# A change to a kernel

A Trainium2 kernel in Tile. Each change is traced through the code before it is run; then its result is given, and at the end why.

## The inputs

From the reference program:

~~~python
D_MODEL = 1024
BATCH = 1
SEQ = 256
DEPTH = 1
N_META = 16
BLOCK = 128
WINDOW = 128
ATTN_PAD = BLOCK - N_META
ATTN_WIDTH = D_MODEL // 2
HEAD_DIM = 64
N_Q_HEADS = ATTN_WIDTH // HEAD_DIM
N_KV_HEADS = 2
GQA = N_Q_HEADS // N_KV_HEADS
KV_WIDTH = N_KV_HEADS * HEAD_DIM
SSM_WIDTH = D_MODEL - ATTN_WIDTH
SSM_CH = 16
SSM_GROUPS = SSM_WIDTH // SSM_CH
SSM_STATE = 64
DT_MIN = 0.001
DT_MAX = 0.1
IN_WIDTH = ATTN_WIDTH + 2 * KV_WIDTH + SSM_WIDTH
PEER_HEADS = 8
PEER_N_KEYS = 128
PEER_EXPERTS = PEER_N_KEYS * PEER_N_KEYS
PEER_TOPK = 16
PEER_DK = 256
PEER_HALF = PEER_DK // 2
PEER_CHUNK = 256
NORM_EPS = 1e-6
MASK_VALUE = -1e30
DEPTH_2 = 2
A_HEADS = D_MODEL // (2 * HEAD_DIM)
B_HEADS = D_MODEL // (4 * HEAD_DIM)
C_HEADS = D_MODEL // (2 * HEAD_DIM)
D_HEADS = D_MODEL // (2 * HEAD_DIM)
D_KV_HEADS = D_HEADS // 4
A_W = A_HEADS * HEAD_DIM
B_W = B_HEADS * 2 * HEAD_DIM
C_W = C_HEADS * HEAD_DIM
D_W = D_HEADS * HEAD_DIM
D_KV_W = D_KV_HEADS * HEAD_DIM
MOBA_TOPK = 3
def setup_inputs(seed=0):
    out = dict(first_inputs(seed))
    for name, value in second_inputs(seed + 1).items():
        if name != "x":
            out[name + "_2"] = value
    return out
def setup_inputs(seed=0):
    import zlib
    import numpy as np
    out = dict(_drawn_inputs(seed))
    spreads = {}
    factors = {'q_norm_g': 3.518,
     'k_norm_g': 3.047,
     'attn_sinks': 38.056,
     'ssm_a_re': 8.0,
     'ssm_glu_b': 5.324,
     'attn_out_g': 3.241,
     'ssm_out_g': 3.164,
     'norm2_g': 3.062,
     'qkn_e_2': 6.618,
     'lam_e_2': 3.998,
     'subln_e_2': 4.211,
     'ln_o_2': 3.708,
     'qkn_o_2': 8.0,
     'phi_pe_2': 7.138}
    for name, (base, spread) in spreads.items():
        noise = np.random.default_rng([zlib.crc32(name.encode()), seed]).standard_normal(out[name].shape)
        drawn = base * np.exp(spread * noise) if base else spread * noise
        out[name] = jnp.asarray(drawn.astype(out[name].dtype))
    for name, factor in factors.items():
        out[name] = (out[name] * factor).astype(out[name].dtype)
    return out
~~~

## The kernel

This version passes the check below. Parts that the changes do not touch are left out, as marked.

~~~python
import math
from contextlib import ExitStack
import numpy as np
import concourse.bass as bass
import concourse.tile as tile
from concourse import mybir
import concourse._compat as _compat
def _quiet(msg, *args, **kwargs):
    pass
_compat.warn_once_per_call_stack = _quiet
_compat.log.warn_once_per_call_stack = _quiet
FT = mybir.dt.float32
# ... lines 13 to 16 left out
OP = mybir.AluOpType
AX = mybir.AxisListType
T = 256
L = 272
# ... lines 21 to 27 left out
QPERM = [0, 4, 1, 5, 2, 6, 3, 7]
# ... lines 29 to 31 left out
def _cols(table, spec):
    off = 0
    for name, n in spec:
        table[name] = (off, off + n)
        off += n
    return off
NPKA = _cols(PKA, [("are", 16), ("aim", 16), ("ldt", 16), ("n1g", 8), ("pow", 7)])
NPK1 = _cols(PK1, [("bre", 256), ("bim", 256), ("cre", 256), ("cim", 256), ("dk", 64), ("glub", 4), ("ag", 4), ("sg", 4),
                   ("qg", 1), ("kg", 1), ("sink", 8), ("m0", 144), ("m1", 272)])
# ... lines 41 to 47 stand in the diff
    def __init__(self, nc, wpool, spool, jobs, bufs, ahead):
        self.nc, self.wpool, self.spool, self.bufs, self.ahead = nc, wpool, spool, bufs, ahead
        self.units = []
        for ap, n, eng in jobs:
            for i in range(ap.shape[1]):
                self.units += [(ap[:, i, q * n:(q + 1) * n], n, eng[(2 * i + q) % len(eng)]) for q in range(2)]
        self.loaded = []
# ... lines 55 to 57 left out
        self.more = None
    def widen(self, pool, n):
        self.more = (pool, n, len(self.cut))
        self.ahead += n
    def load(self, upto):
        while len(self.loaded) <= min(upto, len(self.units) - 1):
            ap, n, _ = self.units[len(self.loaded)]
            t = self.wpool.tile([128, 1024], FT, tag="w", name="w")[:, :n]
            self.issued.append(self.nc.sync.dma_start(t, ap))
            self.loaded.append(t)
    def fill(self):
        while len(self.cut) < min(self.taken + 1 + self.ahead, len(self.units)):
# ... lines 70 to 76 left out
            Lo = pool.tile([128, 1024], FR, tag="L", name="Lo")[:, :n]
            self.last = self.nc.scalar.copy(H, self.loaded[u])
            eng.tensor_sub(Lo, self.loaded[u], H.bitcast(FT))
            self.cut.append((H, Lo))
# ... lines 81 to 84 left out
class Flow:
# ... lines 86 to 89 left out
    def later(self, steps, fn):
        self.due.append([steps, fn])
# ... lines 92 to 118 left out
    def spend(self, t):
        while t > 0:
            d = next(self.bg, None)
            if d is None:
# ... lines 123 to 133 left out
SJ = 8
SC = L // SJ
def first_half(c):
    nc, tc, A = c.nc, c.tc, c.A
    V, G = nc.vector, nc.gpsimd
    f = Flow(c)
    with ExitStack() as ctx:
        one = ctx.enter_context(tc.tile_pool(name="b1", bufs=1, reuse_waits="tile"))
        pin = tc.tile_pool(name="b1in", bufs=1, side="right", reuse_waits="tile")
        inp = pin.__enter__()
        pa = one.tile([128, NPKA], FT, name="pka")
# ... lines 145 to 149 left out
        nc.sync.dma_start(c.cstt, A["cst"])
        c.feed.load(1)
        pk = one.tile([128, NPK1], FT, name="pk1")
        nc.sync.dma_start(pk, A["pk1"])
        c.feed.load(4)
        def P1(n):
            if n in PKA:
                a, b = PKA[n]
                return pa[:, a:b]
            a, b = PK1[n]
            return pk[:, a:b]
        x = c.h
        ssm = Ssm(c, one, P1)
# ... lines 163 to 166 left out
        hH = inp.tile([128, 8, L], FR, name="hH")
        hL = inp.tile([128, 8, L], FR, name="hL")
# ... lines 169 to 174 left out
        nc.scalar.activation(mt, mt, AF.Copy, scale=r[:16, 2:3])
        def turn(k):
            p = c.psum("m")
            nc.tensor.transpose(p[:, 0:16], mt[:, k * 128:(k + 1) * 128], c.ident[:16, :16])
            for th in range(2):
                nc.tensor.transpose(p[:, 16 + th * 128:144 + th * 128], xs[th][:, k * 128:(k + 1) * 128], c.ident)
            g = P1("n1g")[:, k:k + 1]
            c.turned = nc.scalar.activation(hH[:, k], p[:, :L], AF.Copy, scale=g)
            c.split = V.scalar_tensor_tensor(hL[:, k], p[:, :L], g, hH[:, k].bitcast(FT), op0=OP.mult, op1=OP.subtract)
# ... lines 184 to 186 left out
        for q in range(4):
            H, Lo = c.feed.take()
            for k2 in range(2):
                k = 2 * q + k2
                for ct in range(4):
                    s = slice(k2 * 512 + ct * 128, k2 * 512 + (ct + 1) * 128)
                    c.mm3(up[ct][:, :L], H[:, s], Lo[:, s], hH[:, k], hL[:, k], k == 0, k == 7)
# ... lines 194 to 200 left out
        vr = one.tile([128, 2, 128], FT, name="vr")
        vb = one.tile([128, 2, 4, 64], FT, name="vb")
        kT = one.tile([128, L], FT, name="kT")
        qT = one.tile([128, 4, T], FT, name="qT")
# ... lines 205 to 292 left out
        def attention():
# ... lines 294 to 297 left out
            with tc.tile_pool(name="b1a", bufs=1, side="right", reuse_waits="tile") as work:
# ... lines 299 to 301 left out
                for th in range(2):
                    nk = 144 + 128 * th
                    S = work.tile([128, 8, L], FT, tag="S", name="S", bufs=2)
                    st = work.tile([128, 4, 8], FT, tag="st", name="st", bufs=2)
                    for h in range(8):
# ... lines 307 to 309 left out
                        V.tensor_tensor_reduce(out=S[:, h, :nk], in0=sp[:, :nk], in1=P1("m1" if th else "m0"), scale=1.0,
                                               scalar=P1("sink")[:, h:h + 1], op0=OP.add, op1=OP.max, accum_out=st[:, 0, h:h + 1])
# ... lines 312 to 314 left out
                    V.tensor_tensor(st[:, 2], P1("sink"), st[:, 1], op=OP.add)
                    nc.scalar.activation(st[:, 2], st[:, 2], AF.Exp)
                    for h in range(8):
                        nc.scalar.activation(S[:, h, :nk], S[:, h, :nk], AF.Exp, bias=st[:, 1, h:h + 1], accum_out=st[:, 3, h:h + 1])
# ... lines 319 to 321 left out
                    nc.scalar.copy(Pm, S[:, :, 0:16])
                    ready.append((S, st, Pm))
                f.mark("exps")
                c.weighed = []
                for th in range(2):
                    S, st, Pm = ready[th]
                    jobs = [(Pm.rearrange("p h m -> p (h m)"), None)]
                    jobs += [(S[:, h, 16 + 128 * kb:144 + 128 * kb], (h, kb)) for h in range(8) for kb in range(th + 1)]
                    o = c.psum("o")
                    prev = None
                    for j0 in list(range(0, len(jobs), 4)) + [None]:
                        nxt = None
                        if j0 is not None:
                            p = c.psum("m")
                            grp = jobs[j0:j0 + 4]
                            for n, (ap, _) in enumerate(grp):
                                c.weighed.append(nc.tensor.transpose(p[:, n * 128:(n + 1) * 128], ap, c.ident))
                            PT = work.tile([128, 512], FT, tag="PT", name="PT", bufs=2)
                            nc.scalar.copy(PT[:, :len(grp) * 128], p[:, :len(grp) * 128])
                            nxt = (grp, PT)
                            yield 109 * len(grp)
                        if prev:
                            for n, (_, hk) in enumerate(prev[0]):
                                lhs = prev[1][:, n * 128:(n + 1) * 128]
                                if hk is None:
# ... lines 347 to 350 left out
                                nc.tensor.matmul(o[:, h * 64:(h + 1) * 64], lhs, vr[:, kb, b:b + 64],
                                                 start=False, stop=True, skip_group_check=True)
                            yield 214 * len(prev[0])
                        prev = nxt
                    V.tensor_tensor(by_head(attn[:, th]), by_head(o), st[:, 3, :, None].to_broadcast([128, 8, 64]), op=OP.mult)
                    nc.scalar.activation(S[:, 0:2].rearrange("p a b -> p (a b)")[:, :512], attn[:, th], AF.Square, accum_out=ass[:, th:th + 1])
# ... lines 357 to 360 left out
                for k in range(4):
                    p = c.psum("m")
                    for th in range(2):
                        nc.tensor.transpose(p[:, th * 128:(th + 1) * 128], attn[:, th, k * 128:(k + 1) * 128], c.ident)
                    nc.scalar.activation(aH[:, k], p[:, :T], AF.Copy, scale=P1("ag")[:, k:k + 1])
                    V.scalar_tensor_tensor(aL[:, k], p[:, :T], P1("ag")[:, k:k + 1], aH[:, k].bitcast(FT), op0=OP.mult, op1=OP.subtract)
                    yield 220
                yield from out_part(aH, aL, ar)
# ... lines 369 to 371 left out
        work = ctx.enter_context(tc.tile_pool(name="b1g", bufs=1, side="right", reuse_waits="tile"))
        zH, zL, zr = ssm_glu(c, work, P1, ssm.zT, res["glu"])
        for _ in out_part(zH, zL, zr, "pm"):
            pass
class Ssm:
    def __init__(self, c, one, P1):
        self.c, self.nc, self.one, self.P1 = c, c.nc, one, P1
        self.V = c.nc.vector
    def temp(self, name, i):
        return self.one.tile([128, 2304], FT, tag="t%d" % i, name=name)
    def product(self, re, im, a, b, t, E=None, behind=None):
# ... lines 383 to 385 left out
        for op in ops if behind is not None else ():
            self.c.after(op, behind)
        E.tensor_tensor(re, re, t[0], op=OP.subtract)
        return E.tensor_tensor(im, im, t[1], op=OP.add)
    def angles(self):
        nc, V, P1, one = self.nc, self.V, self.P1, self.one
        small = lambda n: one.tile([128, 16], FT, name=n)
        dt, self.ar, th = small("dt"), small("ar"), small("th")
        nc.scalar.activation(dt, P1("ldt"), AF.Exp)
        V.tensor_tensor(th, P1("aim"), dt, op=OP.mult)
        V.tensor_tensor(self.ar, P1("are"), dt, op=OP.mult)
        self.mag = one.tile([128, 2, 16], FT, name="mag")
        nc.scalar.activation(self.mag[:, 0], self.ar, AF.Exp)
        nc.scalar.activation(self.mag[:, 1], self.ar, AF.Exp, scale=float(SJ))
        flat = lambda t: t.rearrange("p n j -> p (n j)")
        ang, kk, s2, s1, pc = (one.tile([128, 7, 16], FT, name="pw%d" % i) for i in range(5))
        V.tensor_tensor(ang, th[:, None, :].to_broadcast([128, 7, 16]), P1("pow")[:, :, None].to_broadcast([128, 7, 16]), op=OP.mult)
# ... lines 403 to 405 left out
        V.tensor_scalar(kk, kk, MAGIC_ROUND, None, op0=OP.subtract)
# ... lines 407 to 410 left out
        nc.scalar.activation(s2, ang, AF.Sin, scale=0.5)
        V.tensor_tensor(s2, s2, s2, op=OP.mult)
        V.tensor_scalar(pcf, s2, -2.0, 1.0, op0=OP.mult, op1=OP.add)
    def coefficients(self):
        nc, V, P1, one = self.nc, self.V, self.P1, self.one
        self.A = A = one.tile([128, 2, 16, SJ + 1], FT, name="A")
        t2 = one.tile([128, 2, 16, 4], FT, name="At")
# ... lines 418 to 421 left out
        for n in (1, 2, 4):
            w = lambda z, k: A[:, z, :, k]
            bc = lambda z: A[:, z, :, n:n + 1].to_broadcast([128, 16, n])
            new = slice(n + 1, 2 * n + 1)
            self.product(A[:, 0, :, new], A[:, 1, :, new], [A[:, z, :, 1:n + 1] for z in range(2)], [bc(z) for z in range(2)],
                         [t2[:, z, :, :n] for z in range(2)])
        nr, den, t0, t1, cr, ci = (one.tile([128, 16], FT, name="c%d" % i) for i in range(6))
        ni = A[:, 1, :, 1]
        V.tensor_scalar(nr, A[:, 0, :, 1], -1.0, None, op0=OP.add)
        V.tensor_tensor(den, P1("are"), P1("are"), op=OP.mult)
        V.tensor_tensor(t0, P1("aim"), P1("aim"), op=OP.mult)
        V.tensor_tensor(den, den, t0, op=OP.add)
        V.reciprocal(den, den)
        V.tensor_tensor(t0, nr, P1("are"), op=OP.mult)
        V.tensor_tensor(t1, ni, P1("aim"), op=OP.mult)
        V.tensor_tensor(cr, t0, t1, op=OP.add)
        V.tensor_tensor(cr, cr, den, op=OP.mult)
        V.tensor_tensor(t0, ni, P1("are"), op=OP.mult)
        V.tensor_tensor(t1, nr, P1("aim"), op=OP.mult)
        V.tensor_tensor(ci, t0, t1, op=OP.subtract)
        V.tensor_tensor(ci, ci, den, op=OP.mult)
        self.c12 = cr, ci
    def powers(self):
        nc, c, V, P1, one, A = self.nc, self.c, self.V, self.P1, self.one, self.A
        cr, ci = self.c12
        bre, bim = (P1(n).rearrange("p (j q) -> p j q", j=16) for n in ("bre", "bim"))
        self.pre = one.tile([128, 4096], FT, tag="T", name="pre")
# ... lines 449 to 453 left out
        self.bd = [one.tile([128, 16, 2, 16], FT, name="bd%d" % i) for i in range(2)]
        for z in range(2):
            nc.gpsimd.memset(self.bd[z], 0.0)
            for g in range(2):
                r = slice(64 * g, 64 * g + 64)
                nc.scalar.copy(self.bd[z][r, :, g], bb[z][r])
        shape = [128, 16, SJ, 16]
        cut = lambda t: t[:, :16 * SJ * 16].rearrange("p (j m q) -> p j m q", j=16, m=SJ)
        self.W = [self.temp("W", z) for z in range(2)]
        t = [self.temp("tw", 2 + z) for z in range(2)]
        self.wdone = self.product(cut(self.W[0]), cut(self.W[1]), [A[:, z, :, :SJ, None].to_broadcast(shape) for z in range(2)],
                     [bb[z][:, :, None, :].to_broadcast(shape) for z in range(2)], [cut(x) for x in t])
    def enter(self, up):
        nc, c, one = self.nc, self.c, self.one
        uP = one.tile([128, 4 * L], FT, tag="uP", name="uP").rearrange("p (a j c) -> p a j c", a=4, j=SJ)
        self.U = U = one.tile([128, 32, SC], FT, name="U")
# ... lines 470 to 475 stand in the diff
            self.had = [nc.sync.dma_start(U[16 * m:16 * m + 16], src[:, j])]
    def maps(self):
        nc, c, V, P1, one = self.nc, self.c, self.V, self.P1, self.one
        self.WT = [self.temp("WT", 2 + z)[:, :2048].rearrange("p (j n) -> p j n", j=16) for z in range(2)]
        for z in range(2):
            for i in range(4):
                p = c.psum("m")
                for k in range(4):
                    nc.tensor.transpose(p[:, k * 128:(k + 1) * 128], self.W[z][:, (4 * i + k) * 128:(4 * i + k + 1) * 128], c.ident)
                nc.scalar.copy(self.WT[z][:, 4 * i:4 * i + 4].rearrange("p a b -> p (a b)"), p)
    def tables(self):
        nc, c, V, one = self.nc, self.c, self.V, self.one
        G = nc.gpsimd
        self.R = R = one.tile([128, 2, 16, SC], FT, name="R")
# ... lines 490 to 492 left out
        for i in range(6):
            n = 2 ** i
            k = min(n, SC - n)
            self.product(R[:, 0, :, n:n + k], R[:, 1, :, n:n + k], [R[:, z, :, :k] for z in range(2)],
                         [self.cs[z][:, 1 + i, :, None].to_broadcast([128, 16, k]) for z in range(2)], [t[:, z, :, :k] for z in range(2)], E=G)
        self.mags = one.tile([128, 16, SC], FT, name="mags")
        nc.scalar.copy(self.mags, self.mag[:, 1, :, None].to_broadcast([128, 16, SC]))
        V.memset(self.mags[:, :, 0:1], 0.0)
    def outputs(self):
        nc, c, V, P1, one = self.nc, self.c, self.V, self.P1, self.one
        A = self.A
        shape = [128, 16, SJ + 1, 16]
        self.G = [one.tile(shape, FT, name="G%d" % z) for z in range(2)]
        C = [P1(n).rearrange("p (j q) -> p j q", j=16)[:, :, None, :].to_broadcast(shape) for n in ("cre", "cim")]
        a = [A[:, z, :, :, None].to_broadcast(shape) for z in range(2)]
        t = [self.temp("tg", z).rearrange("p (j m q) -> p j m q", j=16, q=16) for z in range(2)]
        for op in (V.tensor_tensor(self.G[0], C[0], a[0], op=OP.mult), V.tensor_tensor(t[0], C[1], a[1], op=OP.mult)):
            c.after(op, c.kept)
        V.tensor_tensor(self.G[0], self.G[0], t[0], op=OP.subtract)
# ... lines 512 to 521 stand in the diff
            o = p[q:q + 32, (j // 4) * 128:(j // 4) * 128 + 128]
            for z in range(2):
                m = nc.tensor.matmul(o, self.bd[z][:, j].rearrange("p a b -> p (a b)"), self.G[z][:, j, :SJ].rearrange("p a b -> p (a b)"),
                                     start=(z == 0 and j < 4), stop=(z == 1), tile_position=(0, q), skip_group_check=True)
# ... lines 526 to 544 stand in the diff
                p = c.psum("b")
                for j in range(j0, j0 + n):
                    left = nc.tensor.matmul(p[:, (j - j0) * 2 * SC:(j - j0 + 1) * 2 * SC], self.WT[z][:, j],
                                     self.U[:, 2 * j:2 * j + 2].rearrange("p g c -> p (g c)"), start=True, stop=True)
                v = p[:, :n * 2 * SC].rearrange("p (j g c) -> p j g c", j=n, g=2)
                for g in range(2):
                    r = slice(64 * g, 64 * g + 64)
# ... lines 552 to 557 stand in the diff
        m1, m2 = room("m1", 1), room("m2", 2)
        V.tensor_tensor(m1, st, both(0), op=OP.mult)
        V.tensor_tensor(m2, st, both(1), op=OP.mult)
        V.tensor_tensor(m1[:, 0], m1[:, 0], m2[:, 1], op=OP.add)
        V.tensor_tensor(m1[:, 1], m1[:, 1], m2[:, 0], op=OP.subtract)
        yield 2000
        sc = room("sc", 3)
# ... lines 565 to 568 left out
        V.tensor_tensor(m1, sc, both(0), op=OP.mult)
        V.tensor_tensor(m2, sc, both(1), op=OP.mult)
        t = self.temp("S", 2)
        S = [t[:, 1024 * z:1024 * z + 1024].rearrange("p (j g c) -> p j g c", j=16, g=2) for z in range(2)]
        for z in range(2):
            nc.gpsimd.memset(S[z], 0.0)
            for g in range(2):
# ... lines 576 to 582 stand in the diff
                                    zero[:, None, :].to_broadcast([128, 2, 2048]))
        yield 2000
        zc = self.temp("zc", 3)[:, :2048].rearrange("p (h i j q) -> p h i j q", h=2, i=SJ, j=8)
# ... lines 586 to 620 stand in the diff
            c.after(m, self.ylast)
        for k in range(4):
            for co in range(4):
                m = nc.tensor.matmul(acc[co // 2][:, co % 2 * T:co % 2 * T + T], glu()[:, k * 512 + co * 128:k * 512 + (co + 1) * 128], self.zT[:, k],
                                     start=(k == 0 and co % 2 == 0), stop=(k == 3), skip_group_check=True)
                if k == 0:
                    if co % 2:
                        c.after(m, first)
# ... lines 629 to 632 left out
def ssm_glu(c, work, P1, zT, glu):
    nc = c.nc
    V = nc.vector
    hb = work.tile([128, 4], FT, name="hb")
    V.tensor_scalar(hb, P1("glub"), 0.5, None, op0=OP.mult)
# ... lines 638 to 642 left out
    for co in range(4):
        t = work.tile([128, T], FT, tag="y", name="tg", bufs=2)
        nc.scalar.activation(t, glu[co // 2][:, co % 2 * T:co % 2 * T + T], AF.Tanh, bias=hb[:, co:co + 1], scale=0.5)
        cut = lambda x: x.rearrange("p (i c) -> p i c", i=SJ)
        V.scalar_tensor_tensor(z2[:, co].rearrange("p (c i) -> p i c", i=SJ), cut(t), 1.0, cut(zT[:, co]), op0=OP.add, op1=OP.mult)
        nc.scalar.activation(zH[:, co], z2[:, co], AF.Copy, scale=P1("sg")[:, co:co + 1])
        V.scalar_tensor_tensor(zL[:, co], z2[:, co], P1("sg")[:, co:co + 1], zH[:, co].bitcast(FT), op0=OP.mult, op1=OP.subtract)
        sq = work.tile([128, T], FT, tag="sqz", name="sqz", bufs=4)
        V.tensor_tensor(sq, z2[:, co], z2[:, co], op=OP.mult)
        sqs.append(sq)
    for co, sq in enumerate(sqs):
        for th in range(2):
            nc.tensor.matmul(ps[th][:, 0:1], sq[:, th * 128:(th + 1) * 128], c.cst("ones"), start=(co == 0), stop=(co == 3))
# ... lines 656 to 660 left out
    V.tensor_scalar(zh, zr, 0.5, None, op0=OP.mult)
    return zH, zL, zh
def rows_T(c, h, g, xH, xL):
    nc = c.nc
    for k in range(8):
        p = c.psum()
        for th in range(2):
            nc.tensor.transpose(p[:, th * 128:(th + 1) * 128], h[:, th, k * 128:(k + 1) * 128], c.ident)
        nc.scalar.activation(xH[:, k], p[:, :T], AF.Copy, scale=g[:, k:k + 1])
# ... lines 670 to 674 left out
def peer(c, raw, xH, xL, refill):
    nc, tc, A = c.nc, c.tc, c.A
    V, G = nc.vector, nc.gpsimd
    with ExitStack() as ctx:
# ... lines 679 to 681 left out
        at = [NB * T]
# ... lines 683 to 694 left out
        for n in range(4):
            qp = [c.psum() for _ in range(4)]
            for q in range(4):
                H, Lo = c.feed.take()
                for k2 in range(2):
                    k = 2 * q + k2
                    for ct in range(4):
                        s = slice(k2 * 512 + ct * 128, k2 * 512 + ct * 128 + 128)
                        c.mm3(qp[ct][:, :T], H[:, s], Lo[:, s], hH[:, k], hL[:, k], k == 0, k == 7)
                pk.spend(n)
            if n == 1:
                for th in range(2):
                    nc.scalar.activation(h[:, th], h[:, th], AF.Copy, scale=c.hr[:, th:th + 1])
                rows_T(c, h, c.cst("g2"), xH, xL)
            for ct in range(4):
                j = 4 * n + ct
                nc.scalar.copy(qT[j // 8][:, j % 8], qp[ct][:, :T])
# ... lines 712 to 716 left out
        c.sent.append(pw.tile([128, 2, 32], FT, name="sent3", bufs=1))
# ... lines 718 to 721 left out
        for blk in range(NB):
            H, Lo = c.feed.take()
            p = c.psum()
            for k in range(8):
                s = slice(k * 128, k * 128 + 128)
# ... lines 727 to 739 left out
            if not pk.sends and not fetched:
                fetched = True
                for i in range(8):
                    b = slice(16 * i, 16 * i + 16)
                    pk.wait(nc.gpsimd.dma_start(act[:, b, 128:], c.wscr[:, b]).ins, pk.last)
            want = min(128 // GT, -(-(blk + 1 - first) * (128 // GT) // (GATED - first)))
            while len(built) < min(want + 1, 128 // GT):
                built.append(pick(c, pw, len(built), sel, wT))
# ... lines 748 to 753 left out
        pw = ctx.enter_context(tc.tile_pool(name="pv", bufs=3, reuse_waits="tile"))
        def back(blk):
            ga = pw.tile([128, 2, T], FT, tag="ga", name="ga", bufs=4)
            backs.append(nc.sync.dma_start(ga, c.ascr[blk // AB][:, blk % AB:blk % AB + 2]))
# ... lines 758 to 765 left out
        def mm(w, th, last):
            aH, aL, H, Lo, first = w
            s = slice(th * 128, th * 128 + 128)
# ... lines 769 to 772 left out
        for blk in range(NB):
            if blk % 2 == 0:
                ga = raws.pop(0)
                if blk + 4 < NB:
                    raws.append(back(blk + 4))
            H, Lo = c.feed.take()
            src = act[:, blk]
            V.tensor_tensor(src, ga[:, blk % 2], src, op=OP.mult)
# ... lines 781 to 800 left out
    V.max(out=v[:, 0:8], in_=s)
    V.max_index(i[:, 0:8], v[:, 0:8], s)
    V.match_replace(out=tmp, in_to_replace=v[:, 0:8], in_values=s, imm_value=-3.0e38)
    V.max(out=v[:, 8:16], in_=tmp)
# ... lines 805 to 837 left out
        nc, V = c.nc, c.nc.vector
# ... lines 839 to 903 left out
            V.tensor_scalar(self.sent(n).bitcast(U32)[:, 1], self.code[:, 128 + 32 * n:160 + 32 * n], 128.0, c.cst("tok"), op0=OP.mult, op1=OP.add)
# ... lines 905 to 927 left out
    nc, V = c.nc, c.nc.vector
# ... lines 929 to 937 left out
    nc, V = c.nc, c.nc.vector
# ... lines 939 to 960 left out
class Layer(Flow):
# ... lines 962 to 989 left out
    def mm(self, ps, th, k, H, Lo, k2, n, first, last, src=None):
# ... lines 991 to 1013 left out
    def heads(self, t, g, scale, mark):
        c, nc, r = self.c, self.nc, self.r
        V = nc.vector
        def done(ps):
# ... lines 1018 to 1026 left out
            def turn():
                for th in range(2):
# ... lines 1029 to 1031 left out
                    src, dst = p.rearrange("p (k t) -> p k t", k=4), t[:, :, th * 128:(th + 1) * 128]
# ... lines 1033 to 1056 left out
    def mix_T(self, o, g, th):
# ... lines 1058 to 1063 left out
        src, d = p.rearrange("p (k t) -> p k t", k=4), slice(th * 128, th * 128 + 128)
        mH, mL = self.mH[:, 4 * o:4 * o + 4, d], self.mL[:, 4 * o:4 * o + 4, d]
        nc.scalar.activation(mH, src, AF.Copy, scale=g)
        nc.vector.scalar_tensor_tensor(mL, src, g, mH.bitcast(FT), op0=OP.mult, op1=OP.subtract)
        self.mark("mixed%d%d" % (o, th))
    def add(self, ps, n, th, out=None):
# ... lines 1070 to 1101 left out
    def scores(self, th, q, k, bias, off=0, front=None):
        c, nc = self.c, self.nc
        V = nc.vector
        nk = 128 * (th + 1)
        ts = slice(th * 128, th * 128 + 128)
        S = self.pool.tile([128, 8, T], FT, tag="S", name="S", bufs=2)
# ... lines 1108 to 1120 left out
    def last(self, jobs, v, z, have_v, have_z):
# ... lines 1122 to 1127 left out
        for th in range(2):
            S, st = ready[th]
# ... lines 1130 to 1156 left out
    nc, V = c.nc, c.nc.vector
# ... lines 1158 to 1172 left out
def even(c):
    nc, tc, A = c.nc, c.tc, c.A
    V, G = nc.vector, nc.gpsimd
    with tc.tile_pool(name="ev", bufs=1, reuse_waits="tile") as pool:
# ... lines 1177 to 1191 left out
        def fg():
            yield "bk"
            ready = []
            for th in range(2):
                nk = 128 * (th + 1)
                S, st = y.scores(th, half(qb), half(kb_), lambda h: bias_c[:, h | 1])
# ... lines 1198 to 1208 left out
            for th in range(2):
                S, st, inv = ready[th]
# ... lines 1211 to 1231 left out
def odd(c, out):
    nc, tc, A = c.nc, c.tc, c.A
    V, G = nc.vector, nc.gpsimd
    with tc.tile_pool(name="od", bufs=1, reuse_waits="tile") as pool:
# ... lines 1236 to 1253 left out
        def windows(ps):
# ... lines 1255 to 1261 left out
            src = lambda z, th: raw[:, th, 256:384] if z == 0 else kw[:, th, 0]
# ... lines 1263 to 1283 left out
        def fg():
# ... lines 1285 to 1290 left out
            def ahead(i):
# ... lines 1292 to 1300 left out
                S, st = y.scores(th, half(qd), lambda h: k[64 * (h % 2):64 * (h % 2) + 64], lambda h: bias_c[:, QPERM[h]], 16 * (1 - z),
                                 lambda h, p: V.tensor_tensor(sc[:, h], p, bias[:, h], op=OP.add))
                V.tensor_tensor(st[:, 4], st[:, 3], gh(th, 1 + z), op=OP.mult)
                for h in range(8):
                    V.tensor_scalar(S[:, h, :nk], S[:, h, :nk], st[:, 4, h:h + 1], None, op0=OP.mult)
                if z == 0:
                    cmp_weights(y, sc, gh(th, 0))
                ready[i] = S, sc
            yield from compress(y, XS, w1, gg, kT[0], vbd)
# ... lines 1310 to 1313 left out
            for i in range(4):
# ... lines 1315 to 1317 left out
                S, sc = ready[i]
# ... lines 1319 to 1322 left out
                yield from y.weigh(jobs + [(S[:, h, 128 * kb:128 * kb + 128], val[z](h, kb), o[:, h * 64:h * 64 + 64], False)
# ... lines 1324 to 1328 left out
            yield from y.last([(th, half(qc), half(kc), lambda h: bias_c[:, h]) for th in range(2)], vc, zc, "cv", "cz")
# ... lines 1330 to 1334 left out
    V = nc.vector
# ... lines 1336 to 1346 left out
def blocks(y, raw):
    c, nc, pool = y.c, y.nc, y.pool
    V, G = nc.vector, nc.gpsimd
    X, XS = [], []
    for z in range(2):
        p = c.psum("m")
        for th in range(2):
            nc.tensor.transpose(p[:, th * 128:(th + 1) * 128], raw[:, th, z * 128:(z + 1) * 128], c.ident)
# ... lines 1355 to 1362 left out
        X.append(x)
    yield 2 * STEP
    for z in range(2):
# ... lines 1366 to 1372 left out
        XS.append(xs)
    return XS
def compress(y, XS, w1, gg, kT, vbd):
    c, nc, pool = y.c, y.nc, y.pool
    V = nc.vector
    ph = c.psum("m")
    for z in range(2):
        for n in range(16):
            q = 32 * (n % 4)
            nc.tensor.matmul(ph[q:q + 32, z * 128:(z + 1) * 128], XS[z][:, n], w1[z][:, n * 128:(n + 1) * 128], start=(n < 4), stop=(n >= 12),
                             tile_position=(0, q), skip_group_check=True)
    hp = pool.tile([128, 512], FT, tag="PT", name="hp", bufs=3)[:, :256]
    nc.scalar.copy(hp, ph[:, :256])
    yield STEP
    pt = c.psum("m")
    for z in range(2):
        nc.tensor.transpose(pt[:, z * 128:(z + 1) * 128], hp[:, z * 128:(z + 1) * 128], c.ident)
# ... lines 1390 to 1396 left out
    nc.scalar.activation(h2, h1, AF.Tanh, scale=0.5)
    V.scalar_tensor_tensor(h2, h2, 1.0, h1, op0=OP.add, op1=OP.mult)
    V.tensor_scalar(h2, h2, 0.5, None, op0=OP.mult)
# ... lines 1400 to 1415 left out
    V.tensor_tensor(vbd, p[:, None, :64].to_broadcast([128, 8, 64]), c.cst("bd")[:, :, None].to_broadcast([128, 8, 64]), op=OP.mult)
    yield 2 * STEP
    p2 = c.psum("m")
    nc.tensor.transpose(p2[:, :16], kr, c.ident[:16, :16])
    nc.scalar.activation(kT[:, :16], p2[:, :16], AF.Copy, scale=gg[:, 1:2])
def body(tc, A, out):
# ... lines 1422 to 1424 left out
    with ExitStack() as ctx:
        cpool = ctx.enter_context(tc.tile_pool(name="cst", bufs=1))
# ... lines 1427 to 1430 left out
        cst = cpool.tile([128, NCST], FT, name="cstt")
        c.cstt = cst
        def cget(n):
            a, b = CST[n]
            return cst[:, a:b]
        c.cst = cget
        c.ident = cget("ident")
# ... lines 1438 to 1442 left out
        c.flip = 0
        def evac(dst, src):
            c.flip ^= 1
            if c.flip:
                nc.vector.tensor_copy(dst, src)
            else:
# ... lines 1449 to 1455 stand in the diff
        def raw(pool, ap, tag=None):
            c.nraw += 1
            t = pool.tile([128, 2048], FT, tag=tag or "raw%d" % c.nraw, name="raw%d" % c.nraw)
            nc.sync.dma_start(t, ap)
            return t
        def after(b, a):
            tc.add_manual_dep(b.ins, a.ins.name, mybir.DependencyInfo(mybir.DependencyClass.NoSync, mybir.DependencyReason.DATA), reason="order")
        c.after = after
# ... lines 1464 to 1481 left out
                V.tensor_tensor(t[:, 1], y, y, op=OP.mult)
                V.tensor_tensor(t[:, 1], t[:, 1], t[:, 0], op=OP.mult)
                V.scalar_tensor_tensor(t[:, 2 + i % 2], t[:, 1], 1.5, y, op0=OP.add, op1=OP.mult)
                y = t[:, 2 + i % 2]
            return y
        c.rstd = rstd
# ... lines 1488 to 1494 stand in the diff
            c.h = ph.tile([128, 2, D], FT, name="h")
            psum = banks("psa", p=2, y=1, o=1, m=2, b=2)
            first_half(c)
            psum.__exit__(None, None, None)
            psum = banks("psb", ps=8)
            nc.sync.dma_start(hscr, c.h)
# ... lines 1501 to 1509 left out
            rows_T(c, c.h, cget("g2"), hH, hL)
            with tc.tile_pool(name="hs", bufs=1, reuse_waits="tile") as hp:
# ... lines 1512 to 1517 left out
        def refill(behind):
# ... lines 1519 to 1523 left out
            for m in (nc.sync.dma_start(pk2, A["pk2"]), nc.sync.dma_start(c.x, hscr)):
                after(m, behind)
# ... lines 1526 to 1533 left out
        psum = banks("psc", pr=4, o=1, m=3)
# ... lines 1535 to 1538 left out
def layout(inp):
    f = np.float32
    g = {n: np.asarray(v) for n, v in inp.items()}
    def chunks(w):
        k = w.shape[0] // 128
        return w.reshape(k, 128, -1).transpose(1, 0, 2).reshape(128, -1, 2048)
    A = {}
    A["x"] = g["x"][0]
    A["meta"] = g["meta_tokens"]
    w = g["w_in"][0]
    qp = np.concatenate([np.arange(64 * h, 64 * h + 64) for h in QPERM])
    A["wq"] = chunks(w[:, :512][:, qp])
    A["wkv"] = chunks(w[:, 512:768])
    A["wu"] = chunks(w[:, 768:])
    wo = g["w_out"][0]
    cp = np.arange(512).reshape(2, 8, 2, 16).transpose(0, 2, 1, 3).reshape(-1)
    wo = np.concatenate([wo[:512][qp], wo[512:][cp]], 0)
    A["wo"] = np.concatenate([chunks(wo[r:r + 512, n:n + 512]) for r in (0, 512) for n in (0, 512)], 1)
    A["glu"] = chunks(g["ssm_glu_w"][0][cp][:, cp])
    def states(a):
        return a.reshape(16, 128).T
    def rep(v):
        return np.broadcast_to(v.reshape(1, -1), (128, v.size))
    def col(v, k):
        return v.reshape(k, 128).T
    A["pka"] = np.concatenate([states(g["ssm_a_re"][0]), states(g["ssm_a_im"][0]), states(np.repeat(g["ssm_log_dt"][0][:, None], 64, 1)),
                               col(g["norm1_g"][0], 8), rep(np.array([1, 8, 16, 32, 64, 128, 256], f))], 1)
    dk = np.zeros((8, 16, 4, 16), f)
    for p in range(16):
        dk[:, p, :, p] = g["ssm_d"][0].reshape(4, 8, 16)[:, :, p].T
    dk = dk.reshape(128, 64)
    p1 = [g["ssm_b_re"][0].reshape(16, 128, 16).transpose(1, 0, 2).reshape(128, 256),
          g["ssm_b_im"][0].reshape(16, 128, 16).transpose(1, 0, 2).reshape(128, 256),
          g["ssm_c_re"][0].transpose(0, 2, 1).reshape(16, 128, 16).transpose(1, 0, 2).reshape(128, 256),
          g["ssm_c_im"][0].transpose(0, 2, 1).reshape(16, 128, 16).transpose(1, 0, 2).reshape(128, 256),
          dk, col(g["ssm_glu_b"][0][cp], 4), col(g["attn_out_g"][0][qp], 4), col(g["ssm_out_g"][0][cp], 4),
# ... lines 1575 to 1577 left out
    A["keys"] = g["peer_sub_keys"][0].reshape(16, 128, 128).transpose(2, 0, 1).reshape(128, 1, 2048)
    A["ut"] = g["peer_u"][0].reshape(128, 64, 2, 8, 128).transpose(4, 1, 2, 3, 0).reshape(128, 64, 2048)
    A["pv"] = g["peer_v"][0].reshape(128, 64, 2, 1024).transpose(0, 1, 2, 3).reshape(128, 64, 2048)
    i, j = np.arange(128)[:, None], np.arange(128)[None]
    z = np.zeros((128, 16), f)
    causal = np.where(j <= i, 0.0, NEG).astype(f)
# ... lines 1584 to 1590 stand in the diff
    A["we"] = np.concatenate([chunks(w[:, 512 * n:512 * n + 512]) for n in (4, 5, 6, 0, 1, 2, 7, 3)], 1)
    w = g["w_out_e_2"][0]
    w = np.concatenate([w[512:], w[:512]], 0)
    A["woe"] = np.concatenate([chunks(w[r:r + 512, n:n + 512]) for r in (0, 512) for n in (0, 512)], 1)
    w = g["w_in_o_2"][0]
    gp = np.concatenate([np.arange(3 * h, 3 * h + 3) for h in QPERM])
# ... lines 1597 to 1600 left out
    A["wog"] = t.reshape(8, 128, 280).transpose(1, 0, 2).reshape(128, 2, 1120)
# ... lines 1602 to 1604 left out
    A["phi1"] = g["phi_w1_2"][0].reshape(2, 16, 128, 128).transpose(2, 0, 1, 3).reshape(128, 2, 2048)
    dist = (128 + i - np.arange(256)[None]).astype(np.float64)
    slope = 2.0 ** -np.arange(1.0, 9.0)
    cnt = ((dist >= 0) & (dist <= 128)).astype(f) + ((dist >= 0) & (dist % 4 == 0)) + ((dist >= 0) & (dist % 16 == 0))
# ... lines 1609 to 1611 left out
    A["bias"] = np.stack([ba, bc], 1).astype(f).reshape(128, 2, 2048)
    q = np.arange(256).reshape(2, 128).T[:, :, None, None]
    n = np.arange(16)[None, None, None]
    end = 16 * n + 31
    cb = np.where((end <= q) & (n < 15), -slope[QPERM][None, None, :, None] * (q - end), NEG).astype(f).reshape(128, 256)
    def two(a):
        return np.concatenate([a, a], 1).T
    p2 = [two(g["qkn_e_2"][0]), two(g["qkn_o_2"][0]), rep(g["lam_e_2"][0]), g["subln_e_2"][0][:, None],
          col(g["ln_e_2"][0], 8), col(g["ln_o_2"][0], 8),
          g["phi_pe_2"][0].reshape(2, 16, 128).transpose(2, 0, 1).reshape(128, 32),
          g["phi_w2_2"][0].transpose(1, 0, 2).reshape(128, 128), cb, np.ones((128, 1), f), np.full((128, 1), 0.5, f)]
    A["pk2"] = np.ascontiguousarray(np.concatenate(p2, 1))
    return {n: np.ascontiguousarray(v) for n, v in A.items()}
def kernel(**inputs):
    import concourse.bacc as bacc
    from concourse.bass_utils import run_bass_kernel_spmd
    arrays = layout(inputs)
    nc = bacc.Bacc("TRN2", target_bir_lowering=False, num_devices=1)
    A = {n: nc.dram_tensor("in_" + n, a.shape, FT, kind="ExternalInput").ap() for n, a in arrays.items()}
# ... lines 1631 to 1634 left out
    return r.results[0]["out_0"].reshape(1, T, D)
~~~

## The check

Each version is built for the chip and then run in the instruction-level simulator with its race detector on. The run must end, and the outputs must be finite and agree with the reference within bounds. A version can fail by a data race, a semaphore race, a deadlock, NaN or inf, wrong values, a read of memory that it has not written, or a refusal by the build. The simulator fills memory that was never written with NaN and refuses most reads of bytes that still belong to an earlier tile. Tile gives a tile its slot at its first write; tiles of one tag take their slots in the order in which the code first writes them, while other ready work may be reordered; a deadlock over slots is found when the kernel is built. The race detector takes semaphore waits and drains, with what follows from them, as order. Queue order serves between TensorE's matmuls and transposes, except in the row-tile case below; on another engine it does not order a compute instruction's write after an earlier compute instruction's read, whatever the distance. It also counts as data races, when nothing orders them, two engines on one PSUM bank and 32-partition quadrant, reads included; two matmuls from different row tiles of one tiling mode into one bank and quadrant; and two Pool instructions in which different Q7 cores both read or both write the same 16 partitions, the cores being counted from each operand's start partition. A wait on an engine's compute instruction covers its earlier compute instructions. Most reads of SBUF or PSUM bytes last written under another tensor's name are refused, padding included.

## Change 1, to the kernel above

~~~diff
--- before.py
+++ after.py
@@ -41,7 +41,7 @@
 NPK2 = _cols(PK2, [("qe", 4), ("qo", 6), ("lam", 256), ("subln", 1), ("lne", 8), ("lno", 8), ("pe", 32), ("phi2", 128),
                    ("cb", 256), ("one", 1), ("half", 1)])
 CST = {}
-NCST = _cols(CST, [("ident", 128), ("iota", 128), ("bd", 8), ("ones", 1), ("g2", 8), ("tok", 1)])
+NCST = _cols(CST, [("ident", 128), ("iota", 128), ("bd", 8), ("ones", 1), ("g2", 8), ("tok", 1), ("gm", 2)])
 class Ctx:
     pass
 class Feed:
@@ -470,6 +470,7 @@
         for ct in range(4):
             nc.scalar.copy(uP[:, ct].rearrange("p j c -> p c j"), up[ct][:, :L].rearrange("p (c j) -> p c j", j=SJ))
             nc.sync.dma_start(c.udr[ct * 128:(ct + 1) * 128], uP[:, ct])
+        self.uP = uP
         src = c.udr.rearrange("(g q) j c -> q j g c", q=16)
         for j in range(SJ):
             m = SJ - 1 - j
@@ -512,10 +513,15 @@
         c.after(V.tensor_tensor(self.G[1], C[0], a[1], op=OP.mult), c.kept)
         V.tensor_tensor(t[1], C[1], a[0], op=OP.mult)
         V.scalar_tensor_tensor(self.G[1], self.G[1], -1.0, t[1], op0=OP.mult, op1=OP.subtract)
+    def apart(self):
+        nc, c = self.nc, self.c
+        self.Ub = self.one.tile([128, 4096], FT, tag="T", name="Ub")[:, :4 * SJ * 64].rearrange("p (a j g c) -> p a j g c", a=4, j=SJ, g=2)
+        for g in range(2):
+            nc.scalar.activation(self.Ub[:, :, :, g].rearrange("p a j c -> p (a j) c"), self.uP[:, :, :, 2:].rearrange("p a j c -> p (a j) c"),
+                                 AF.Copy, scale=c.cst("gm")[:, g:g + 1])
     def response(self, left):
         nc, c, V, P1, one = self.nc, self.c, self.V, self.P1, self.one
-        K = one.tile([128, 4 * L], FT, tag="uP", name="K")[:, :4 * (2 * SJ - 1) * 16].rearrange("p (a m q) -> p a m q", a=4, q=16)
-        V.memset(K[:, :, :SJ - 1], 0.0)
+        self.K = K = one.tile([128, 4 * L], FT, tag="uP", name="K")[:, :4 * SJ * 16].rearrange("p (a m q) -> p a m q", a=4, q=16)
         p = c.psum("m")
         for j in range(16):
             q = 32 * (j % 4)
@@ -526,19 +532,29 @@
                 c.after(m, last if z or j else left)
                 last = m
         p4 = p.rearrange("p (a m q) -> p a m q", a=4, m=SJ)
-        V.tensor_tensor(K[:, :, SJ - 1], p4[:, :, 0], P1("dk").rearrange("p (a q) -> p a q", a=4), op=OP.add)
-        nc.scalar.copy(K[:, :, SJ:], p4[:, :, 1:])
-        nc.sync.dma_start(c.kdr.rearrange("(a p) n -> p a n", p=128), K.rearrange("p a m q -> p a (m q)"))
-        self.T = one.tile([128, 4096], FT, tag="T", name="T").rearrange("p (g n) -> p g n", g=32)
-        src = c.kdr.rearrange("(g q) n -> q g n", q=16)
-        for m in range(SJ):
-            t = nc.sync.dma_start(self.T[16 * m:16 * m + 16], src[:, :, 16 * m:16 * m + 128])
-        self.had.append(t)
+        V.tensor_tensor(K[:, :, 0], p4[:, :, 0], P1("dk").rearrange("p (a q) -> p a q", a=4), op=OP.add)
+        nc.scalar.copy(K[:, :, 1:], p4[:, :, 1:])
+    def own(self):
+        nc, c = self.nc, self.c
+        self.y = [c.psum(t) for t in "ybbo"]
+        for b, y in enumerate(self.y):
+            prev = None
+            for jj in range(4):
+                r = slice(32 * jj, 32 * jj + 32)
+                for s in range(SJ):
+                    m = nc.tensor.matmul(y[0:64, 128 * jj + 16 * s:128 * jj + 128], self.Ub[r, b, s].rearrange("p g c -> p (g c)"),
+                                         self.K[r, b, :SJ - s].rearrange("p m q -> p (m q)"), start=(jj == 0 and s == 0), stop=False,
+                                         tile_position=(32 * jj, 0), skip_group_check=True)
+                    if prev is not None:
+                        c.after(m, prev)
+                    prev = m
+            yield 0
     def run(self, glu, out):
         nc, c, V, one = self.nc, self.c, self.V, self.one
         yield 8000
         self.maps()
         self.outputs()
+        self.apart()
         st = self.temp("s", 0)[:, :2 * 16 * SC].rearrange("p (z j c) -> p z j c", z=2, j=16)
         for j0, n in ((0, 6), (6, 5), (11, 5)):
             for z in range(2):
@@ -552,6 +568,7 @@
                     nc.scalar.copy(st[r, z, j0:j0 + n], v[r, :, g])
             yield 0
         self.response(left)
+        yield from self.own()
         flat = lambda t: t.rearrange("p j c -> p (j c)")
         both = lambda z: self.R[:, None, z].to_broadcast([128, 2, 16, SC])
         room = lambda n, i: self.temp(n, i)[:, :2 * 16 * SC].rearrange("p (z j c) -> p z j c", z=2, j=16)
@@ -576,7 +593,6 @@
                 r = slice(64 * g, 64 * g + 64)
                 V.tensor_tensor(S[z][r, :, g], m1[r, z, :, 1:SC - 1], m2[r, 1 - z, :, 1:SC - 1], op=(OP.subtract, OP.add)[z])
         zero = self.temp("zero", 1)[:, :2048]
-        nc.gpsimd.tensor_copy(zero[:, :4], self.T[:, :, 0][:, :4])
         nc.gpsimd.memset(zero, 0.0)
         for i in range(4):
             nc.gpsimd.dma_start(c.wscr[:, 32 * i:32 * i + 32].rearrange("p b t -> p (b t)").rearrange("p (a n) -> p a n", n=2048),
@@ -586,35 +602,26 @@
         self.zT = self.temp("zT", 0)[:, :4 * T].rearrange("p (a t) -> p a t", a=4)
         n = SC - 2
         for b in range(4):
-            y = c.psum("yb"[b % 2])
-            prev = None
+            y = self.y[b]
             for jj in range(4):
                 j = 4 * b + jj
-                o = slice(128 * jj, 128 * jj + 128)
-                for g in range(2):
-                    q = 32 * g
-                    m = nc.tensor.matmul(y[q:q + 32, o], self.U[:, 2 * j + g, 2:], self.T[:, 2 * j + g], start=(jj == 0), stop=False,
-                                         tile_position=(0, q), skip_group_check=True)
-                    if prev is not None:
-                        c.after(m, prev)
-                    prev = m
                 for z in range(2):
-                    m = nc.tensor.matmul(y[0:64, o], S[z][:, j].rearrange("p g c -> p (g c)"), self.G[z][:, j, 1:].rearrange("p a b -> p (a b)"),
-                                         start=False, stop=(z == 1), skip_group_check=True)
+                    m = nc.tensor.matmul(y[0:64, 128 * jj:128 * jj + 128], S[z][:, j].rearrange("p g c -> p (g c)"),
+                                         self.G[z][:, j, 1:].rearrange("p a b -> p (a b)"), start=False, stop=(z == 1), skip_group_check=True)
             self.ylast = m
             h, j0 = b // 2, 4 * (b % 2)
             nc.scalar.activation(zc[0:64, h, :, j0:j0 + 4].rearrange("p i j q -> p j i q"),
                                      y[0:64].rearrange("p (j i q) -> p j i q", j=4, i=SJ), AF.Gelu)
             yield 500
         for h in range(2):
-            p = c.psum("by"[h])
+            p = c.psum("y")
             for i in range(SJ):
                 nc.tensor.transpose(p[:, 64 * i:64 * i + 64], zc[0:64, h, i].rearrange("p j q -> p (j q)"), c.ident[:64, :64])
             V.tensor_copy(self.zT[:, 2 * h:2 * h + 2].rearrange("p g (i c) -> p g i c", i=SJ), p.rearrange("p (i g c) -> p g i c", i=SJ, g=2))
         yield "exps"
         acc = [c.psum("b") for _ in range(2)]
         yield 1500
-        for u, i in [(10, 0)] + [(u, 1) for u in range(11, 15)]:
+        for u, i in [(10, 0)]:
             if u < len(c.feed.issued):
                 c.after(c.feed.issued[u], self.had[i])
         for m in c.weighed:
@@ -1449,7 +1456,7 @@
                 nc.scalar.copy(dst, src)
         c.evac = evac
         P, V = nc.gpsimd, nc.vector
-        LE = [P, P, V]
+        LE = [V]
         jobs = [(A["wu"], 1024, [P]), (A["wkv"], 1024, [V]), (A["wq"], 1024, [V]), (A["wo"], 1024, [V]), (A["wqy"], 1024, [V]),
                 (A["ut"], 1024, [V]), (A["pv"], 1024, [V]), (A["we"], 1024, LE), (A["woe"], 1024, LE), (A["wod"][:, :2], 1024, LE),
                 (A["wog"], 560, LE), (A["wod"][:, 2:], 1024, LE), (A["woo"], 1024, LE)]
@@ -1488,7 +1495,6 @@
         c.small = small
         c.hscr = hscr = tc.dram_tile([128, 2, D], FT, name="hscr")
         c.udr = tc.dram_tile([512, SJ, SC], FT, name="udr")
-        c.kdr = tc.dram_tile([512, (2 * SJ - 1) * 16], FT, name="kdr")
         c.ascr = [tc.dram_tile([128, AB, T], FT, name="ascr%d" % i) for i in range(NB // AB)]
         c.wscr = tc.dram_tile([128, NB, 128], FT, name="wscr")
         with tc.tile_pool(name="ph", bufs=1, reuse_waits="tile") as ph:
@@ -1584,7 +1590,8 @@
     prev = np.where(j > i, 0.0, NEG).astype(f)
     cst = [np.eye(128, dtype=f), np.broadcast_to(np.arange(128, dtype=f)[None], (128, 128)),
            (i // 16 == np.arange(8)[None]).astype(f),
-           np.ones((128, 1), f), col(g["norm2_g"][0], 8), np.arange(128, dtype=f)[:, None]]
+           np.ones((128, 1), f), col(g["norm2_g"][0], 8), np.arange(128, dtype=f)[:, None],
+           (i // 16 % 2 == np.arange(2)[None]).astype(f)]
     A["pk1"] = np.concatenate(p1 + [z, causal, z, prev, causal], 1)
     A["cst"] = np.ascontiguousarray(np.concatenate(cst, 1))
     w = g["w_in_e_2"][0]
~~~

### Trace

1. Hunks in order.
- CST gains "gm", 2 columns.
- enter stores `self.uP = uP`.
- New apart: tile Ub on tag "T", two ScalarE copies of uP scaled by gm.
- response: K (tag "uP") shrinks to 4·8·16 = 512 columns; memset removed.
- K is written at m=0 and m=1..7; the kdr store, tile T and its 8 loads are removed. New own: four PSUM tiles, tags y, b, b, o, 32 matmuls each at `tile_position=(32 * jj, 0)`.
- run calls apart, then own after response.
- The gpsimd copy from self.T is removed.
- The y loop takes `self.y[b]` and drops the U×T matmuls.
- The transposes use tag "y" twice.
- The manual order list shrinks to (10, 0).
- LE = [V].
- kdr removed.
- layout appends gm: (p // 16) % 2 == g.

2. Constant. gm is appended last in both CST and the cst list, shape [128, 2]; row p holds 1 in column g when its 16-channel group has parity g. The offsets agree. `self.had` now has one entry, and only index 0 is used.

3. apart. Ub is cut to 4·8·64 = 2048 columns, (a, j, g, c) = (4, 8, 2, 32). The output `Ub[:, :, :, g]` has a stride 512 and j stride 64, so (a j) merges into 32 rows of 32. The source uP has SC = 272/8 = 34; a stride 272 = 8·34, j stride 34, merge valid; `2:` leaves 32 columns. Scale is a [128, 1] fp32 SBUF pointer. uP was written by `nc.scalar.copy(uP[:, ct]...)` for ct 0..3, all 1088 columns. Both g are written, so all 2048 columns of Ub are defined.

4. Slots in SBUF. Tag "T" has one slot: pre, then Ub, which waits for pre's readers (partly left out). Tag "uP": K waits for uP's readers, now the udr DMAs plus the two apart activations. apart depends on nothing from response, so no cycle forms there.

5. K. `K[:, :, 0]` = p4[:, :, 0] + dk, and `K[:, :, 1:]` = p4[:, :, 1:], shape (4, 7, 16) on both sides. All 512 columns are written before own reads them, so the removed memset leaves no gap. The VectorE and ScalarE reads of p are same-bank accesses of two engines within one tile, which Tile serializes.

6. Operands in own. lhsT `Ub[r, b, s]` is 32 partitions × 64 columns from partition 32·jj; rhs `K[r, b, :SJ - s]` is 32 partitions × 16·(8−s). The output is y[0:64, 128·jj+16s : 128·jj+128], also 16·(8−s) wide. jj=0, s=0: columns 0..128; s=7: 112..128; jj=3, s=7: 496..512. The operand start partitions 0, 32, 64, 96 match the row tile position, and the output starts at partition 0, column tile 0, as the Trainium skill page "TensorE: Matmul & The Clock Gate" requires.

7. Values in own. In response j = 4a + jj lands at partition 32·(j%4), column block j//4, so K[32jj + 16g + q', a] is the kernel for group 2j+g. uP partition 32jj+16g+q' of block a is channel 128a+32jj+16g+q', group 8a+2jj+g = 2j+g. The mask puts group g into output rows 32g..32g+32. Input step s times lag m lands at step s+m. Indexing agrees with `y[0:64, 128 * jj:...]` for j = 4b+jj.

8. Written-bits. The start at jj=0, s=0 clears bits over the bank for quadrants 0 and 1. For jj=1, s=0 the columns 128..256 have clear bits and are overwritten; s≥1 adds. The later S×G matmuls add onto set bits. Each y has its own bank, so no other start intervenes. The values close if the writes are in order.

9. Are the writes ordered across jj? For one b, all 32 matmuls write the same tile y, partitions 0..63, so one bank, quadrants 0 and 1. The matmul (jj=0, s=7) uses row tile 0; the next, (jj=1, s=0), uses row tile 32; then 64 and 96. All share the tiling of 32 rows × 64 columns. The link between them is `c.after(m, prev)`, which adds a `DependencyClass.NoSync` edge: queue order with no semaphore. The columns do not overlap, 112..128 against 128..256, and two TensorE instructions in one bank get queue order only. The Trainium skill page "PSUM — Partial Sum Buffer" states that different row tiles cannot access the same bank at the same time, that software must synchronize them, and that such a pair raises a collision even at disjoint columns of the bank and quadrant. The check counts exactly this pair as a data race and excludes queue order across row tiles. The removed matmuls used `tile_position=(0, q)`, row tile 0 throughout, which is why the old chain was enough. No wait or drain is printed between jj steps; `yield 0` comes only after a whole bank. The race is present at b=0, jj 0 to 1, on every schedule.

10. PSUM slots, which the build would meet earlier. Pool psa has y=1, b=2, o=1. self.y[1], self.y[2] take the two b slots after the st copies release the six earlier b tiles; those copies precede in code. acc takes b after the Gelu reads of y[1], y[2]. The two "y" transposes wait on y[0]'s Gelu and then on the first copy, a straight chain. self.y[3] takes tag "o", shared with attention's o tiles. Those are created after `f.mark("exps")`, and run reaches `yield "exps"` only after the Gelu of y[3]. Which of the two is first written in code depends on the interleaving in Flow, whose lines are left out. If y[3] is first, its release needs S, G and zc, none of which reads attention's o. With y[3] first, the printed lines show no cycle.

11. Removed waits. The gpsimd copy tied `zero` to T's loads; `zero` is still written whole by `nc.gpsimd.memset(zero, 0.0)` before its DMAs, on tag t1 after m2's readers. The dropped (u, 1) edges were NoSync ordering of feed loads, carrying no data. kdr's writer and readers shown are removed together. LE = [V] moves fp32 SBUF `tensor_sub` to VectorE, a legal operand set, with Tile supplying the waits.

12. Weighing. The build side shows no certain refusal; the "o" slot sharing is a possible but unshown deadlock. Values and initialisation close in steps 3, 5, 7 and 8. Step 9 gives a certain fault: consecutive matmuls from row tiles 0 and 32 into one bank and quadrant, ordered only by a NoSync edge. The forecast is a data race in own, on the first bank.

Verdict before the run: it fails with a data race (chance of passing: 10 in 100).

### Result

The version failed with a data race.

~~~text
PsumBankConflict: PSUM bank conflict (core 0): PE WRITE(y_762) and the earlier PE WRITE(y_762) both use PSUM bank 0, partitions 0-31, and nothing orders them: the earlier instruction is PE instruction #348 and engine PE is only synchronized with PE instructions through #339. PSUM collision: two Tensor Engine matmuls from different row tiles (stationary operands at SBUF partitions 0 and 32, tiling mode 32x64) write the same PSUM bank quadrant (partitions 0-63 and 0-63) without ordering. The PE array runs different row tiles of one tiling mode concurrently; on trn2 this is NRT error 1004 (PSUM_COLLISION) at 4 or more fp32 columns per matmul and silently wrong sums at 1-2 columns.
Prior Instruction I-773 :  PE Matmult out=[dt.float32@y_762_set+112:[[512, 64], [1, 16]]] in=[dt.float32@K_726_set:[[1088, 32], [1, 16]], dt.float32@Ub_672_set+448:[[4096, 32], [1, 64]]] start_tensor_calc=False stop_tensor_calc=False tile_size=(32, 64) tile_position=(0, 0) 
Current Instruction I-774 :  PE Matmult out=[dt.float32@y_762_set+128:[[512, 64], [1, 128]]] in=[dt.float32@K_726_set+34816:[[1088, 32], [1, 128]], dt.float32@Ub_672_set+131072:[[4096, 32], [1, 64]]] start_tensor_calc=False stop_tensor_calc=False tile_size=(32, 64) tile_position=(32, 0) 
~~~

## Trying a fix

Step 9 found this: I-773 (position (0, 0), column 112) and I-774 (position (32, 0), column 128) both write `y_762`, bank 0, linked by NoSync `c.after` only. Give each `jj` its own bank, with blocks `b` as columns: one row tile per bank, where queue order serves.

~~~diff
--- before.py
+++ after.py
@@ -538,11 +538,11 @@
         nc, c = self.nc, self.c
         self.y = [c.psum(t) for t in "ybbo"]
-        for b, y in enumerate(self.y):
+        for jj, y in enumerate(self.y):
             prev = None
-            for jj in range(4):
-                r = slice(32 * jj, 32 * jj + 32)
+            r = slice(32 * jj, 32 * jj + 32)
+            for b in range(4):
                 for s in range(SJ):
-                    m = nc.tensor.matmul(y[0:64, 128 * jj + 16 * s:128 * jj + 128], self.Ub[r, b, s].rearrange("p g c -> p (g c)"),
-                                         self.K[r, b, :SJ - s].rearrange("p m q -> p (m q)"), start=(jj == 0 and s == 0), stop=False,
+                    m = nc.tensor.matmul(y[0:64, 128 * b + 16 * s:128 * b + 128], self.Ub[r, b, s].rearrange("p g c -> p (g c)"),
+                                         self.K[r, b, :SJ - s].rearrange("p m q -> p (m q)"), start=(b == 0 and s == 0), stop=False,
                                          tile_position=(32 * jj, 0), skip_group_check=True)
                     if prev is not None:
@@ -599,23 +599,23 @@
                                     zero[:, None, :].to_broadcast([128, 2, 2048]))
         yield 2000
-        zc = self.temp("zc", 3)[:, :2048].rearrange("p (h i j q) -> p h i j q", h=2, i=SJ, j=8)
+        zc = self.temp("zc", 3)[:, :2048].rearrange("p (h i b k q) -> p h i b k q", h=2, i=SJ, b=2, k=4)
         self.zT = self.temp("zT", 0)[:, :4 * T].rearrange("p (a t) -> p a t", a=4)
         n = SC - 2
-        for b in range(4):
-            y = self.y[b]
-            for jj in range(4):
+        for jj in range(4):
+            y = self.y[jj]
+            for b in range(4):
                 j = 4 * b + jj
                 for z in range(2):
-                    m = nc.tensor.matmul(y[0:64, 128 * jj:128 * jj + 128], S[z][:, j].rearrange("p g c -> p (g c)"),
+                    m = nc.tensor.matmul(y[0:64, 128 * b:128 * b + 128], S[z][:, j].rearrange("p g c -> p (g c)"),
                                          self.G[z][:, j, 1:].rearrange("p a b -> p (a b)"), start=False, stop=(z == 1), skip_group_check=True)
             self.ylast = m
-            h, j0 = b // 2, 4 * (b % 2)
-            nc.scalar.activation(zc[0:64, h, :, j0:j0 + 4].rearrange("p i j q -> p j i q"),
-                                     y[0:64].rearrange("p (j i q) -> p j i q", j=4, i=SJ), AF.Gelu)
+            for h in range(2):
+                nc.scalar.activation(zc[0:64, h, :, :, jj].rearrange("p i b q -> p b i q"),
+                                     y[0:64, 256 * h:256 * h + 256].rearrange("p (b i q) -> p b i q", b=2, i=SJ), AF.Gelu)
             yield 500
         for h in range(2):
             p = c.psum("y")
             for i in range(SJ):
-                nc.tensor.transpose(p[:, 64 * i:64 * i + 64], zc[0:64, h, i].rearrange("p j q -> p (j q)"), c.ident[:64, :64])
+                nc.tensor.transpose(p[:, 64 * i:64 * i + 64], zc[0:64, h, i].rearrange("p b k q -> p (b k q)"), c.ident[:64, :64])
             V.tensor_copy(self.zT[:, 2 * h:2 * h + 2].rearrange("p g (i c) -> p g i c", i=SJ), p.rearrange("p (i g c) -> p g i c", i=SJ, g=2))
         yield "exps"
~~~

Each of the four banks now sees one 32-row tile in `own`, and its single start precedes every other write there. The later S and G matmuls use all 128 rows, another tiling mode, and add to the same columns. `zc` keeps its byte order: j within a half is 4·b+jj. PSUM tags and counts stay. The risks are that both transposes now wait for all four banks' Gelu, and a later fault hidden by the early stop; neither shows in the printed lines. Chance of passing: 77 in 100.

The patched version passed the check.

The pass confirms that one row tile per bank in `own` is ordered enough, and that `zc` carries the right values; it was not run on a chip. The patch cures the fault and adds no wait inside `own`. It adds waits later: the transposes for h=0 needed the Gelu of two banks, now of four. The forecast's "neither shows in the printed lines" is false of that wait: the Gelu now writes both halves for each `jj`.

## Why change 1 failed

The rule comes from the Trainium skill page "PSUM — Partial Sum Buffer": different row tiles of one tiling mode may not write one bank and quadrant unsynchronized. The removed U×T matmuls had the same chain but used `tile_position=(0, q)`, always row tile 0, so queue order protected them.

A chip would be harmed too: that page reports error 1004 from 4 fp32 columns per matmul up, and these writes are 16 to 128 wide (not run on a chip).

The trace in hindsight. Step 9 decided it, naming the pair of row tiles and the first bank. One attribution in it is loose: the page's measurement at disjoint columns belongs to pairs of different engines. For this TensorE pair the message reports the conflict, with writes from column 112 and from column 128.

Steps 4 and 10 rested on left-out lines (pre's readers, the interleaving in Flow). The version built and ran, so the slot deadlock doubted on tag "o" did not arise; the patched version also keeps "ybbo".

The values of steps 7 and 8 were not run to the end in the layout of change 1; the patched version checks them only with bank and column block swapped.

To carry over. When a change adds matmuls whose `tile_position` row varies, list for each PSUM bank and quadrant the row tiles that write it. A NoSync order edge does not separate two row tiles of one tiling mode, even on disjoint columns.
